# A change to a kernel

A Trainium2 kernel in Tile. Each change is traced through the code before it is run; then its result is given, and at the end why.

## The inputs

From the reference program:

~~~python
D_MODEL = 1024
BATCH = 1
SEQ = 1024
DEPTH = 1
GRID_W = 64
CTX_LEN = 256
HEAD_DIM = 64
NA_HEADS = 8
NA_WIDTH = NA_HEADS * HEAD_DIM
NA_WIN_H = 8
NA_WIN_W = 16
HY_WIDTH = D_MODEL // 2
HY_ORDER = 2
HY_SHORT = 3
HY_EMB = 33
HY_BANDS = (HY_EMB - 1) // 2
HY_FFN = 64
HY_FAST_DECAY = 0.3
HY_SLOW_DECAY = 1.5
HY_TARGET = 1e-2
HY_FILTER_SCALE = 0.008
HY_PROJ = (HY_ORDER + 1) * HY_WIDTH
FFN_HIDDEN = -(-(8 * D_MODEL) // (3 * 256)) * 256
N_MOD = 6
ROPE_THETA = 10000.0
RMS_EPS = 1e-6
NEG_INF = -1e30
IN_SPLITS = (NA_WIDTH, 2 * NA_WIDTH, 3 * NA_WIDTH, 3 * NA_WIDTH + HY_WIDTH,
             3 * NA_WIDTH + 2 * HY_WIDTH, 3 * NA_WIDTH + HY_PROJ, 3 * NA_WIDTH + HY_PROJ + D_MODEL)
IN_WIDTH = 3 * NA_WIDTH + HY_PROJ + 2 * D_MODEL
kernel_name = 'hybrid_na_hyena_dit_block'
_drawn_inputs = setup_inputs
def setup_inputs(seed: int = 0) -> dict:
    key = jax.random.key(seed)
    ks = jax.random.split(key, 32)
    f32 = jnp.float32
    def nrm(k, shape, scale):
        return jax.random.normal(k, shape, f32) * scale
    return {
        'x': nrm(ks[0], (BATCH, SEQ, D_MODEL), 1.0),
        'c': nrm(ks[1], (BATCH, D_MODEL), 1.0),
        'ctx': nrm(ks[2], (BATCH, CTX_LEN, D_MODEL), 1.0),
        'c_ctx': nrm(ks[3], (D_MODEL,), 1.0),
        'w_ada': nrm(ks[4], (DEPTH, D_MODEL, N_MOD * D_MODEL), D_MODEL ** -0.5),
        'b_ada': nrm(ks[5], (DEPTH, N_MOD * D_MODEL), 0.02),
        'norm1_g': 1.0 + nrm(ks[6], (DEPTH, D_MODEL), 0.02),
        'norm2_g': 1.0 + nrm(ks[7], (DEPTH, D_MODEL), 0.02),
        'w_in': nrm(ks[8], (DEPTH, D_MODEL, IN_WIDTH), D_MODEL ** -0.5),
        'na_rpb': nrm(ks[9], (DEPTH, NA_HEADS, 2 * NA_WIN_H - 1, 2 * NA_WIN_W - 1), 0.1),
        'hy_conv_w': nrm(ks[10], (DEPTH, HY_SHORT, HY_PROJ), HY_SHORT ** -0.5),
        'hy_conv_b': nrm(ks[11], (DEPTH, HY_PROJ), 0.02),
        'hy_ffn_w1': nrm(ks[12], (DEPTH, HY_EMB, HY_FFN), HY_EMB ** -0.5),
        'hy_ffn_b1': nrm(ks[13], (DEPTH, HY_FFN), 0.1),
        'hy_ffn_w2': nrm(ks[14], (DEPTH, HY_FFN, HY_FFN), HY_FFN ** -0.5),
        'hy_ffn_b2': nrm(ks[15], (DEPTH, HY_FFN), 0.1),
        'hy_sin_freq': 1.0 + nrm(ks[16], (DEPTH, HY_FFN), 0.05),
        'hy_ffn_w3': nrm(ks[17], (DEPTH, HY_FFN, 2 * HY_ORDER * HY_WIDTH), HY_FILTER_SCALE),
        'hy_bias': nrm(ks[18], (DEPTH, HY_ORDER, HY_WIDTH), 0.2),
        'w_na_o': nrm(ks[19], (DEPTH, NA_WIDTH, D_MODEL), NA_WIDTH ** -0.5),
        'w_hy_o': nrm(ks[20], (DEPTH, HY_WIDTH, D_MODEL), HY_WIDTH ** -0.5),
        'w_out': nrm(ks[21], (DEPTH, D_MODEL, D_MODEL), D_MODEL ** -0.5),
        'ffn_w1': nrm(ks[22], (DEPTH, D_MODEL, FFN_HIDDEN), D_MODEL ** -0.5),
        'ffn_w3': nrm(ks[23], (DEPTH, D_MODEL, FFN_HIDDEN), D_MODEL ** -0.5),
        'ffn_w2': nrm(ks[24], (DEPTH, FFN_HIDDEN, D_MODEL), FFN_HIDDEN ** -0.5),
        'final_g': 1.0 + nrm(ks[25], (D_MODEL,), 0.02),
    }
def setup_inputs(seed=0):
    import zlib
    import numpy as np
    out = dict(_drawn_inputs(seed))
    spreads = {}
    factors = {'norm1_g': 3.081, 'norm2_g': 6.051, 'na_rpb': 8.0, 'final_g': 2.835}
    for name, (base, spread) in spreads.items():
        noise = np.random.default_rng([zlib.crc32(name.encode()), seed]).standard_normal(out[name].shape)
        drawn = base * np.exp(spread * noise) if base else spread * noise
        out[name] = __import__('jax').numpy.asarray(drawn.astype(out[name].dtype))
    for name, factor in factors.items():
        out[name] = (out[name] * factor).astype(out[name].dtype)
    return out
~~~

## The kernel

This version passes the check below. Parts that the changes do not touch are left out, as marked.

~~~python
import math
from contextlib import ExitStack
import numpy as np
import concourse.bass as bass
import concourse.tile as tile
from concourse import mybir
from concourse.masks import make_identity
F32 = mybir.dt.float32
F32R = mybir.dt.float32r
AF = mybir.ActivationFunctionType
ALU = mybir.AluOpType
AX = mybir.AxisListType
PSUM = bass.MemoryType.PSUM
DRAM = bass.MemoryType.DRAM
P = 128
D = 1024
# ... lines 17 to 22 stand in the diff
S2 = math.sqrt(0.5)
RPB_FRONT = 144
RPB_LEN = 784
RPB_LOW = 95
RPB_WIN = 528
CBASE = (0, 8, 24, 32)
COFF = (15, 7, 7, -1)
TWO_PI = 2.0 * math.pi
C1 = 6.28125
C2 = TWO_PI - C1
MAGIC = 12582912.0
PI_LO = float(np.nextafter(np.float32(math.pi), np.float32(0)))
if PI_LO > math.pi:
    PI_LO = float(np.nextafter(np.float32(PI_LO), np.float32(0)))
def _constants():
    f32 = np.float32
# ... lines 39 to 41 left out
    fwd = np.zeros((4, P, 2, 3, P), f32)
    inv = np.zeros((4, P, 2, 3, P), f32)
    for ci, ks in enumerate(CLASSES):
        for j, kk in enumerate(ks):
# ... lines 46 to 49 left out
            fwd[ci, :, j, 0], fwd[ci, :, j, 1], fwd[ci, :, j, 2] = c, s, -s
            inv[ci, :, j, 0], inv[ci, :, j, 1], inv[ci, :, j, 2] = c.T, -s.T, s.T
    out["dft_f"], out["dft_i"] = fwd, inv
    L = T
# ... lines 54 to 59 left out
    out["feat"] = np.ascontiguousarray(np.concatenate([z.T, z[rev].T], 0))
    lo, hi = math.log(1e-2) / 1.5, math.log(1e-2) / 0.3
    deltas = np.abs(np.linspace(lo, hi, 512, dtype=f32))
    dec = np.exp((-t[:, None] * deltas[None, :]).astype(np.float64)).astype(f32) * f32(2.0 ** -10)
    drev = dec[rev].copy()
    drev[0] = 0.0
    both = np.stack([dec, drev], 1).reshape(4, 2, P, 2, 2, 256)
    out["decay"] = np.ascontiguousarray(both.transpose(4, 0, 3, 2, 1, 5)).reshape(2, 4, 2, P, 512)
    tok = np.arange(T)
    rows, cols = (tok // 64).astype(f32), (tok % 64).astype(f32)
    invf = (f32(10000.0) ** (-np.arange(16, dtype=f32) / f32(16))).astype(f32)
    cs, sn = np.zeros((P, T), f32), np.zeros((P, T), f32)
# ... lines 72 to 76 left out
    blk = lambda t: t.reshape(P, 2, 8, 4, 16).transpose(0, 1, 3, 2, 4).reshape(P, T)
# ... lines 78 to 83 left out
    for rb in range(2):
        for r in range(8):
            st = min(max(8 * rb + r - 4, 0), 8) - 4 * rb
            for k in range(12):
                if not st <= k < st + 8:
                    tab[r, 4 * rb:4 * rb + 4, k, :] = NEG
        for cb in range(4):
            for q in range(16):
                st = min(max(16 * cb + q - 8, 0), 48) - CBASE[cb]
                for k in range(32):
                    if not st <= k < st + 16:
# ... lines 95 to 98 left out
def _layout(i):
# ... lines 100 to 104 left out
    out["cc"] = C(np.stack([A("c")[0].reshape(8, P).T, A("c_ctx").reshape(8, P).T], -1))
# ... lines 106 to 108 left out
    out["ng"] = C(np.stack([A("norm1_g")[0].reshape(8, P).T, A("norm2_g")[0].reshape(8, P).T], 1))
# ... lines 110 to 124 left out
    for n, s in (("w_na_o", "wna"), ("w_hy_o", "why")):
        out[s] = C(A(n)[0].reshape(4, P, 8, P).transpose(2, 1, 0, 3)).reshape(8, P, 512)
    out["wout"] = C(A("w_out")[0].reshape(8, P, D))
    for n, s in (("ffn_w1", "w1"), ("ffn_w3", "w3")):
        out[s] = C(A(n)[0].reshape(8, P, NH, P).transpose(2, 1, 0, 3)).reshape(NH, P, D)
    out["w2"] = C(A("ffn_w2")[0].reshape(NH, P, D))
    out["fg"] = C(A("final_g")[None])
    return out
def _merged(*gens):
    live = [[g, n, 0] for g, n in gens]
    while live:
        live.sort(key=lambda e: (e[2] + 0.5) / e[1])
        e = live[0]
        try:
            n = next(e[0])
# ... lines 140 to 147 stand in the diff
class Block:
    def __init__(self, tc, a, out, dump=None):
        self.tc, self.nc, self.a, self.out = tc, tc.nc, a, out
        self.ready = {}
    def split(self, hi, lo, src):
        self.nc.scalar.copy(hi, src)
        self.nc.vector.tensor_sub(lo, src, hi.bitcast(F32))
    def weights(self, pool, src, n=D, tag="w"):
        nc = self.nc
        raw = pool.tile([P, D], F32, tag=tag + "r", name=tag + "r")[:, :n]
        nc.sync.dma_start(raw, src)
        hi = pool.tile([P, D], F32R, tag=tag + "h", name=tag + "h")[:, :n]
        lo = pool.tile([P, D], F32R, tag=tag + "l", name=tag + "l")[:, :n]
        self.split(hi, lo, raw)
        return hi, lo
    def gemm(self, ps, w, x, nk, width=512, pos=0):
        nc = self.nc
        (wh, wl), (xh, xl) = w, x
# ... lines 166 to 172 left out
    def setup(self, pool):
        nc, a = self.nc, self.a
        self.ident = pool.tile([P, P], F32, name="ident")
        make_identity(nc, self.ident)
# ... lines 177 to 193 left out
    def ada_early(self, pool, psf, ps):
        nc = self.nc
        b = pool.tile([P, 512], F32, tag="htmp", name="msb", bufs=3)
        nc.scalar.copy(b[:, 0:256], ps[:, 0:256])
        nc.vector.tensor_copy(b[:, 256:512], ps[:, 256:512])
        pt = psf.tile([P, 512], F32, tag="f", name="ada_t")
        for j in range(4):
            nc.tensor.transpose(pt[:, j * P:(j + 1) * P], b[:, j * P:(j + 1) * P], self.ident)
        v = pt.rearrange("p (k s j w) -> p s w j k", k=4, s=2, j=2)
        cols = lambda t: t.rearrange("p (j k) -> p j k", j=2)
        for w in range(2):
            sh, sc = cols(self.mod1[:, w, 1, :]), cols(self.mod1[:, w, 0, :])
            nc.vector.tensor_tensor(sh, v[:, 0, w], cols(self.bcol[:, 0, :]), op=ALU.add)
            nc.vector.tensor_tensor(sc, v[:, 1, w], cols(self.bcol[:, 1, :]), op=ALU.add)
            nc.vector.scalar_tensor_tensor(sc, sc, 1.0, cols(self.ng[:, 0, :]), op0=ALU.add, op1=ALU.mult)
# ... lines 209 to 215 left out
    def modulated(self, pool, psf, xs, n, mod, hi, lo):
        nc = self.nc
        for k in range(8):
            pt = psf.tile([P, 512], F32, tag="f", name="hT_ps")
            for j in range(n):
                nc.tensor.transpose(pt[:, j * P:(j + 1) * P], xs[j][:, k * P:(k + 1) * P], self.ident)
# ... lines 222 to 229 left out
    def hidden(self, pool, wpool, mp, hid, w3, hT, hcT, psf):
# ... lines 231 to 233 left out
        ps = psf.tile([P, 512], F32, tag="f", name="ada_ps")
        def load(j):
            x = pool.tile([P, D], F32, tag="x", name="x", bufs=10)
            nc.sync.dma_start(x, a["x"][j * P:(j + 1) * P, :] if j < 8 else a["ctx"][(j - 8) * P:(j - 7) * P, :])
            xs.append(x)
# ... lines 239 to 245 left out
        for k in range(8):
# ... lines 247 to 251 left out
            if k == 0:
                self.filter_hidden(mp, hid, psf)
            if 1 <= k < 5:
                load(k - 1)
            if k == 5:
                self.ready[4] = self.weights(wpool, a["w_in"][4])
        normed(0, 4, "rstd1")
        self.ada_early(pool, psf, ps)
        self.ready[5] = self.weights(wpool, a["w_in"][5])
        for j in range(4, 10):
            load(j)
        nc.gpsimd.dma_start(w3, a["fw3"])
        self.modulated(pool, psf, xs[0:4], 4, self.mod1[:, 0], hT[0][:, :, 0:512], hT[1][:, :, 0:512])
        normed(4, 6, "rstd1b")
        self.modulated(pool, psf, xs[4:8], 4, self.mod1[:, 0], hT[0][:, :, 512:T], hT[1][:, :, 512:T])
        self.modulated(pool, psf, xs[8:], 2, self.mod1[:, 1], hcT[0], hcT[1])
    def filter_hidden(self, pool, hid, psf):
# ... lines 269 to 271 left out
        z = pool.tile([66, T], F32, name="feat")
# ... lines 273 to 280 left out
        h1 = pool.tile([P, T], F32, name="fh1")
        for w, src, b, dst in ((w1, z, 0, h1), (w2, h1, 1, hid)):
            arg = pool.tile([P, T], F32, tag="farg", name="farg", bufs=1)
            kf = pool.tile([P, T], F32, tag="fkf", name="fkf", bufs=1)
            for h in range(2):
                sl = slice(h * 512, (h + 1) * 512)
                ps = psf.tile([P, 512], F32, tag="f", name="mlp_ps")
                nc.tensor.matmul(ps, w, src[:, sl], start=True, stop=True)
                nc.vector.tensor_scalar(arg[:, sl], ps, col[:, b:b + 1], col[:, 2:3], op0=ALU.add, op1=ALU.mult)
            nc.vector.tensor_scalar(kf, arg, 1.0 / TWO_PI, MAGIC, op0=ALU.mult, op1=ALU.add)
            nc.vector.tensor_scalar(kf, kf, MAGIC, None, op0=ALU.subtract)
            nc.vector.scalar_tensor_tensor(arg, kf, -C1, arg, op0=ALU.mult, op1=ALU.add)
            nc.vector.scalar_tensor_tensor(arg, kf, -C2, arg, op0=ALU.mult, op1=ALU.add)
            nc.vector.tensor_scalar(arg, arg, PI_LO, -PI_LO, op0=ALU.min, op1=ALU.max)
            nc.scalar.activation(dst, arg, AF.Sin)
    def filters(self, pool, psf, hid, w3):
        nc, a = self.nc, self.a
        for hf in range(2):
# ... lines 299 to 317 stand in the diff
                                               op0=ALU.mult, op1=ALU.add)
                x = pool.tile([P, 4, 2, 256], F32, tag="v8", name="fx")
                nc.vector.tensor_add(x[:, :, 0, :], v[1][:, :, 0, :], v[1][:, :, 1, :])
# ... lines 321 to 334 stand in the diff
        def level2(kappa, w):
            be = math.pi * (2 * kappa + 1) / 8
            t, g = math.tan(be), math.cos(be)
            x = pool.tile([P, 2, 2, 256], F32, tag="t4", name="x2")
            nc.vector.scalar_tensor_tensor(x[:, :, 0, :], w[:, 2:4, 1, :], t, w[:, 2:4, 0, :], op0=ALU.mult, op1=ALU.add)
            nc.vector.scalar_tensor_tensor(x[:, :, 1, :], w[:, 2:4, 0, :], -t, w[:, 2:4, 1, :], op0=ALU.mult, op1=ALU.add)
            fl = lambda u: u.rearrange("p a b c -> p (a b c)")
            for k, sg in ((kappa, g), (kappa + 4, -g)):
# ... lines 343 to 352 stand in the diff
            x = pool.tile([P, 2, 256], F32, tag="t2", name="x3", bufs=2)
            nc.vector.scalar_tensor_tensor(x[:, 0], b[:, 1, 1], t, b[:, 1, 0], op0=ALU.mult, op1=ALU.add)
# ... lines 355 to 366 stand in the diff
        nc.tensor.matmul(ps, m[:, 0], v.rearrange("p a b -> p (a b)"), start=True, stop=False)
# ... lines 368 to 374 stand in the diff
        nc.sync.dma_start(u, self.zd[o][hf])
        wp = pool.tile([P, 4, 2, 256], F32, tag="v8", name="wp")
        wm = pool.tile([P, 4, 2, 256], F32, tag="v8", name="wm")
        nc.vector.scalar_tensor_tensor(wp[:, :, 0, :], u[:, 4:8], S2, u[:, 0:4], op0=ALU.mult, op1=ALU.add)
        nc.scalar.mul(wp[:, :, 1, :], u[:, 4:8], -S2)
        nc.vector.scalar_tensor_tensor(wm[:, :, 0, :], u[:, 4:8], -S2, u[:, 0:4], op0=ALU.mult, op1=ALU.add)
        nc.scalar.mul(wm[:, :, 1, :], u[:, 4:8], S2)
        es = {}
        wk = {}
# ... lines 384 to 390 stand in the diff
                uv = us[j].rearrange("p (a b) -> p a b", a=2)
                t1 = pool.tile([P, 2, 256], F32, tag="t1", name="t1", bufs=1)
                t2 = pool.tile([P, 2, 256], F32, tag="t1b", name="t2", bufs=1)
                nc.vector.tensor_tensor(t1, uv, ks[:, 0:1, :].broadcast_to((P, 2, 256)), op=ALU.mult)
                nc.vector.tensor_tensor(t2, uv, ks[:, 1:2, :].broadcast_to((P, 2, 256)), op=ALU.mult)
# ... lines 396 to 402 stand in the diff
        def combine(ci, pb, bp):
            k = CLASSES[ci][0]
            e = pool.tile([P, 2, 2, 256], F32, tag="b", name="e", bufs=4)
            al = math.pi * (2 * k + 1) / 16
            t = math.tan(al)
            nc.vector.tensor_add(e[:, 0].rearrange("p a b -> p (a b)"), pb, bp)
            d = pool.tile([P, 2, 256], F32, tag="t2", name="d3", bufs=2)
            nc.vector.tensor_sub(d.rearrange("p a b -> p (a b)"), pb, bp)
            nc.vector.scalar_tensor_tensor(e[:, 1, 0], d[:, 1], -t, d[:, 0], op0=ALU.mult, op1=ALU.add)
            nc.vector.scalar_tensor_tensor(e[:, 1, 1], d[:, 0], t, d[:, 1], op0=ALU.mult, op1=ALU.add)
            es[k] = (e, math.cos(al))
            if ci % 2:
                kap = k - 4
                (ea, ca), (eb, cb) = es.pop(kap), es.pop(k)
                w = pool.tile([P, 4, 2, 256], F32, tag="v8", name="wk")
                d = pool.tile([P, 2, 2, 256], F32, tag="t4", name="d2")
                nc.vector.tensor_scalar_mul(ea[:, 1], ea[:, 1], ca)
                nc.vector.tensor_add(w[:, 0], ea[:, 0], eb[:, 0])
                nc.vector.tensor_sub(d[:, 0], ea[:, 0], eb[:, 0])
                nc.vector.scalar_tensor_tensor(w[:, 1], eb[:, 1], cb, ea[:, 1], op0=ALU.mult, op1=ALU.add)
                nc.vector.scalar_tensor_tensor(d[:, 1], eb[:, 1], -cb, ea[:, 1], op0=ALU.mult, op1=ALU.add)
                be = math.pi * (2 * kap + 1) / 8
                t = math.tan(be)
# ... lines 426 to 441 stand in the diff
        y = pool.tile([P, 8, 256], F32, tag="v8", name="yo")
        nc.vector.tensor_scalar_mul(w0[:, 2:4], w0[:, 2:4], c0)
        nc.vector.tensor_add(y[:, 0:2], w0[:, 0:2, 0, :], w2[:, 0:2, 0, :])
        nc.vector.scalar_tensor_tensor(y[:, 2:4], w2[:, 2:4, 0, :], c2, w0[:, 2:4, 0, :], op0=ALU.mult, op1=ALU.add)
        nc.vector.tensor_sub(fl(w0[:, 0:2]), fl(w0[:, 0:2]), fl(w2[:, 0:2]))
        nc.vector.scalar_tensor_tensor(fl(w0[:, 2:4]), fl(w2[:, 2:4]), -c2, fl(w0[:, 2:4]), op0=ALU.mult, op1=ALU.add)
        nc.vector.tensor_sub(y[:, 4:8], w0[:, :, 0, :], w0[:, :, 1, :])
        nc.vector.tensor_tensor(y[:, 0:4], y[:, 0:4], hx[:, 0:4], op=ALU.mult)
# ... lines 450 to 476 stand in the diff
            w = self.ready.pop(f)
            if i + 1 < len(chunks) and chunks[i + 1] not in self.ready:
                with self.tc.high_priority():
                    self.ready[chunks[i + 1]] = self.weights(wpool, self.a["w_in"][chunks[i + 1]])
            st = self.stg.tile([P, T], F32, tag="o", name="proj")
            ps = []
            for h in range(2):
                sl = slice(h * 512, (h + 1) * 512)
                ps.append(psg.tile([P, 512], F32, tag="g", name="in_ps"))
                self.gemm(ps[h], w, hT, 8, 512, h * 512)
                if f < 4:
                    nc.scalar.mul(st[:, sl].rearrange("p (c r i) -> p c r i", c=4, r=8),
                                  ps[h].rearrange("p (r c i) -> p c r i", r=8, c=4), 0.125)
                elif f < 12:
                    nc.scalar.copy(st[:, sl], ps[h])
                elif f < 24:
                    j = f - 12
                    c0, c1, c2, cb = (self.cw[:, j, n:n + 1] for n in range(4))
                    nc.scalar.activation(st[:, sl], ps[h], AF.Identity, bias=cb, scale=c1)
                    def tap(d0, d1, src, c):
                        nc.vector.scalar_tensor_tensor(st[:, d0:d1], src, c, st[:, d0:d1], op0=ALU.mult, op1=ALU.add)
                    if h == 0:
                        tap(1, 512, ps[0][:, 0:511], c0)
                        tap(0, 511, ps[0][:, 1:512], c2)
                    else:
                        tap(512, 513, ps[0][:, 511:512], c0)
                        tap(513, T, ps[1][:, 0:511], c0)
                        tap(511, T - 1, ps[1], c2)
# ... lines 505 to 514 stand in the diff
            elif f < 12:
                turn.append((st, 8, self.vd.rearrange("(n p) c -> p n c", p=P)[:, :, (f - 8) * P:(f - 7) * P]))
            elif f < 24:
                g, cc = j // 4, j % 4
                turn.append((st, 8, (self.zd[0] if g == 0 else self.hxd[g - 1])[cc // 2][:, :, (cc % 2) * P:(cc % 2 + 1) * P]))
# ... lines 520 to 526 stand in the diff
                else:
                    turn.append((sc, 2, self.vcd.rearrange("(n p) c -> p n c", p=P)[:, :, (f - 8) * P:(f - 7) * P]))
            yield
    def attention(self, pool, kpool, prep, pss, pst, psy):
        nc, a = self.nc, self.a
        rope = [kpool.tile([P, T], F32, name=f"rope{j}") for j in range(4)]
        for j in range(4):
            nc.sync.dma_start(rope[j], a["rope"][j])
        hot = kpool.tile([P, P], F32R, name="hot")
        nc.gpsimd.dma_start(hot, a["hot"])
        mask = kpool.tile([P, 2, 384], F32R, name="mask")
        nc.gpsimd.dma_start(mask, a["mask"])
        vg = self.vd.rearrange("(r c) f -> r c f", c=64)
        nbias = 3
        bias = [kpool.tile([P, 640], F32, name=f"bias{i}") for i in range(nbias)]
        for b in bias:
            nc.vector.memset(b[:, 0:256], 0.0)
        swap = [i ^ 16 for i in range(32)]
        tiles = {}
        def prepare(pr):
# ... lines 547 to 555 left out
            tl["kr"] = [prep.tile([P, T], F32R, tag=n, name=n, bufs=2) for n in ("krh", "krl")]
            x = prep.tile([P, 512], F32, tag="raw", name="kcraw", bufs=3)
            nc.sync.dma_start(x[:, 0:TC], self.kcd[pr])
            tl["kc"] = [prep.tile([P, TC], F32R, tag=n, name=n, bufs=2) for n in ("kch", "kcl")]
            self.split(*tl["kc"], x[:, 0:TC])
            for h in range(2):
                sl = slice(512 * h, 512 * h + 512)
                for nm, src in (("k", self.qkd[4 + pr]), ("q", self.qkd[pr])):
                    x = prep.tile([P, 512], F32, tag="raw", name=nm + "raw", bufs=3)
                    nc.sync.dma_start(x, src[:, sl])
                    s = prep.tile([P, 512], F32, tag="shuf", name="shuf", bufs=2)
                    nc.vector.stream_shuffle(s, x, swap)
                    if nm == "q":
                        q = [prep.tile([P, 512], F32R, tag=n, name=n, bufs=3) for n in ("qh", "ql")]
                        self.split(*q, x)
                        tl["q"].append(q)
# ... lines 572 to 575 left out
                    if nm == "q":
                        q = [prep.tile([P, 512], F32R, tag=n, name=n, bufs=3) for n in ("qrh", "qrl")]
                        self.split(*q, x)
                        tl["qr"].append(q)
# ... lines 580 to 583 left out
        def scores(it, pr, rb, cb, hh):
# ... lines 585 to 593 left out
            kc = [t[b:b + 64] for t in tl["kc"]]
            ps = pss.tile([P, T], F32, tag="s", name="s_ps")
# ... lines 596 to 599 left out
            for i, (qq, kk) in enumerate(((1, 0), (0, 1), (0, 0))):
                nc.tensor.matmul(nb, qs[qq], kw[kk], start=False, stop=(i == 2))
            for i, (qq, kk) in enumerate(((1, 0), (0, 1), (0, 0))):
                nc.tensor.matmul(cx, qc[qq], kc[kk], start=(i == 0), stop=(i == 2))
# ... lines 604 to 611 left out
        def turn(pe):
            pt = pst.tile([P, T], F32, tag="t", name="pt_ps")
            for c in range(5):
                nc.tensor.transpose(pt[:, c * P:(c + 1) * P], pe[:, c * P:(c + 1) * P], self.ident)
            pts = pool.tile([P, 640], F32, tag="pts", name="pts", bufs=4)
            nc.scalar.copy(pts, pt[:, 0:640])
            return pts
        yrow = {}
        def values(pts, pr, rb, cb):
# ... lines 621 to 628 left out
            if rb == 0 and cb == 0:
                yrow[0] = pool.tile([P, T], F32, tag="yrow", name="yrow", bufs=2)
            dst = yrow[0].rearrange("p (r c) -> p r c", c=64)[:, 8 * rb:8 * rb + 8, 16 * cb:16 * cb + 16]
            nc.scalar.copy(dst, yp[:, 0:P].rearrange("p (r c) -> p r c", c=16))
# ... lines 633 to 636 left out
        yield
        one, two = {}, {}
        for it in range(len(items) + 4):
# ... lines 640 to 644 left out
            if 0 <= j < len(items):
                two[j] = turn(one.pop(j))
            j = it - 3
            if 0 <= j < len(items) and j % 2:
                values((two.pop(j - 1), two.pop(j)), *items[j][:3])
            if it % 2:
                yield
    def hyena_out(self, pool, wo, ps1):
        nc, a = self.nc, self.a
        yh = [pool.tile([P, 4, T], F32R, name=n, bufs=1) for n in ("yhh", "yhl")]
        for c in range(4):
            for h in range(2):
                sl = slice(h * 512, (h + 1) * 512)
                raw = pool.tile([P, 512], F32, tag="g", name="yhraw")
                nc.sync.dma_start(raw, self.yhd[c][:, sl])
                self.split(yh[0][:, c, sl], yh[1][:, c, sl], raw)
        yield
        for f in range(8):
            w = self.weights(wo, a["why"][f], 512, "wf")
            for h in range(2):
                sl = slice(h * 512, (h + 1) * 512)
                ps = ps1.tile([P, 512], F32, tag="f", name="hy_ps")
                self.gemm(ps, w, yh, 4, 512, h * 512)
                g = pool.tile([P, 512], F32, tag="g", name="ghy")
                nc.sync.dma_start(g, self.gd[8 + f][:, sl])
                nc.vector.tensor_tensor(g, ps, g, op=ALU.mult)
                nc.gpsimd.dma_start(self.hyd[f][:, sl], g)
                yield
    def ada_sums(self, pool):
        nc, a = self.nc, self.a
        for part in range(2, 6):
            acc = pool.tile([P, D], F32, tag="aacc", name="aacc", bufs=1)
            nc.vector.memset(acc, 0.0)
            nc.sync.dma_start(acc[0:1, :], a["b_ada"][0:1, part * D:(part + 1) * D])
            for k in range(8):
# ... lines 680 to 686 stand in the diff
        for h in range(2):
            sl = slice(h * 512, (h + 1) * 512)
            acc = pool.tile([P, 512], F32, tag="acc", name="acc")
            nc.sync.dma_start(acc, self.accd[part][:, sl])
            ps = psf.tile([P, 512], F32, tag="f", name="al_ps")
            if gate is not None:
                nc.tensor.matmul(ps, self.ones, acc, start=True, stop=True)
                nc.scalar.copy(gate[:, sl], ps)
                continue
            for k in range(4):
                nc.tensor.matmul(ps[:, 2 * k:2 * k + 2], acc[:, k * P:(k + 1) * P], self.ones[:, 0:2],
                                 start=True, stop=True)
            src = ps[:, 0:8].rearrange("p (k t) -> p k t", t=2)[:, :, 0]
            ks = slice(4 * h, 4 * h + 4)
            if part == 3:
                nc.vector.tensor_copy(self.mod2[:, 1, ks], src)
            else:
                nc.vector.scalar_tensor_tensor(self.mod2[:, 0, ks], src, 1.0, self.ng[:, 1, ks],
                                               op0=ALU.add, op1=ALU.mult)
        yield
    def run(self):
        tc, nc, a = self.tc, self.nc, self.a
        with ExitStack() as top:
            E = top.enter_context
            cpool = E(tc.tile_pool(name="const", bufs=1))
            dr = E(tc.tile_pool(name="scratch", bufs=1, space=DRAM))
            dt = lambda n, s: dr.tile(list(s), F32, name=n)
            self.spec = [[[[dt(f"spec{o}{h}{c}{j}", (P, 512)) for j in range(2)] for c in range(4)]
                          for h in range(2)] for o in range(2)]
            self.zd = [[dt(f"z{o}{h}", (P, 8, 256)) for h in range(2)] for o in range(2)]
            self.hxd = [[dt(f"hx{o}{h}", (P, 8, 256)) for h in range(2)] for o in range(2)]
            self.yhd = [dt(f"yh{c}", (P, T)) for c in range(4)]
            self.qkd = [dt(f"qk{c}", (P, T)) for c in range(8)]
            self.kcd = [dt(f"kc{c}", (P, TC)) for c in range(4)]
            self.vd = dt("vtok", (T, 512))
            self.vcd = dt("vctok", (TC, 512))
            self.yad = [dt(f"ya{c}", (P, T)) for c in range(4)]
            self.hyd = [dt(f"hyo{c}", (P, T)) for c in range(8)]
            self.accd = {j: dt(f"acc{j}", (P, D)) for j in range(2, 6)}
            self.gd = [dt(f"gate{c}", (P, T)) for c in range(16)]
            self.setup(cpool)
            with ExitStack() as s1:
                E1 = s1.enter_context
                hpool = E1(tc.tile_pool(name="hT", bufs=1))
# ... lines 731 to 737 stand in the diff
                w3 = fpool0.tile([P, D], F32, name="fw3")
                hcT = [fpool0.tile([P, 8, TC], F32R, name=n) for n in ("hcTh", "hcTl")]
                with tc.tile_pool(name="mlp", bufs=1, side="right") as mp:
# ... lines 741 to 758 stand in the diff
                g1 = gp.tile([P, D], F32, name="g1")
                g2 = gp.tile([P, D], F32, name="g2")
                wf = E3(tc.tile_pool(name="wf", bufs=2))
                with ExitStack() as s4:
                    E4 = s4.enter_context
                    pss = E4(tc.tile_pool(name="pss", bufs=2, space=PSUM))
                    pst = E4(tc.tile_pool(name="pst", bufs=1, space=PSUM))
                    psy = E4(tc.tile_pool(name="psy", bufs=1, space=PSUM))
                    ps1 = E4(tc.tile_pool(name="ps1", bufs=1, space=PSUM))
                    kp = E4(tc.tile_pool(name="attk", bufs=1, side="right"))
                    pp = E4(tc.tile_pool(name="prep", bufs=2, side="right"))
                    ap = E4(tc.tile_pool(name="att", bufs=2))
                    hp = E4(tc.tile_pool(name="hyo", bufs=2))
                    lp = E4(tc.tile_pool(name="adal2", bufs=1))
                    def late():
                        for part, g in ((2, g1), (3, None), (4, None), (5, g2)):
                            yield from self.ada_late(lp, ps1, part, g)
                    _merge((self.attention(ap, kp, pp, pss, pst, psy), 35), (self.hyena_out(hp, wf, ps1), 17), (late(), 4))
                psf = E3(tc.tile_pool(name="psf3", bufs=8, space=PSUM))
                xpool = E3(tc.tile_pool(name="x1", bufs=1))
                x1 = [xpool.tile([P, D], F32, name=f"x1_{j}") for j in range(8)]
                with tc.tile_pool(name="w4b", bufs=3, side="right") as mp:
                    with tc.tile_pool(name="w4", bufs=2, side="right") as wp:
                        last = self.mix(wp, wf, mp, psf, g1, x1)
                    hp = E3(tc.tile_pool(name="h2", bufs=1))
                    h2 = [[hp.tile([P, 8, 512], F32R, name=f"h2{h}{n}") for n in "hl"] for h in range(2)]
                    with tc.tile_pool(name="n5", bufs=2) as np_:
                        for half in range(2):
# ... lines 787 to 789 left out
                            if half == 0:
                                self.ready["w1"] = self.weights(wf, a["w1"][0], D, "wf")
                                self.ready["w3"] = self.weights(wf, a["w3"][0], D, "wf")
                self.ffn(s3, wf, psf, g2, x1, h2)
    def mix(self, wp, wo, mp, psf, g1, x1):
        nc, a = self.nc, self.a
        ya = [wp.tile([P, 4, T], F32R, name=n, bufs=1) for n in ("yah", "yal")]
        for c in range(4):
            raw = wp.tile([P, T], F32, tag="yaraw", name="yaraw", bufs=4)
# ... lines 799 to 802 left out
        for f in range(8):
            wn = self.weights(wo, a["wna"][f], 512, "wf")
            raw = wp.tile([P, D], F32, tag="wor4", name="wor", bufs=2)
# ... lines 806 to 809 left out
            m = [mp.tile([P, T], F32R, tag=t, name=t) for t in ("mh", "ml")]
            for h in range(2):
# ... lines 812 to 814 left out
                ga = wp.tile([P, 2, 512], F32, tag="gate", name="gate")
# ... lines 816 to 820 left out
            gs.append((m, w))
# ... lines 822 to 843 left out
    def second_norm(self, np_, psf, x1, half, h2):
# ... lines 845 to 847 left out
        for jj in range(4):
            t = np_.tile([P, D], F32, tag="xn", name="xn", bufs=4)
            nc.scalar.activation(t, x1[4 * half + jj], AF.Square, accum_out=ssq[:, jj:jj + 1])
            xn.append(t)
# ... lines 852 to 855 left out
    def ffn(self, s3, wf, psf, g2, x1, h2):
        tc, nc, a = self.tc, self.nc, self.a
        wp = s3.enter_context(tc.tile_pool(name="w6", bufs=2))
        fg = wp.tile([P, D], F32, name="fg", bufs=1)
# ... lines 860 to 862 left out
        for c in range(NH):
            wa = self.ready.pop("w1", None) or self.weights(wf, a["w1"][c], D, "wf")
            wb = self.ready.pop("w3", None) or self.weights(wf, a["w3"][c], D, "wf")
            raw = wp.tile([P, D], F32, tag="w2r", name="w2r", bufs=1)
            nc.sync.dma_start(raw, a["w2"][c])
            nc.vector.tensor_tensor(raw, raw, g2, op=ALU.mult)
            w2 = [wp.tile([P, D], F32R, tag=t, name=t, bufs=G) for t in ("w2h", "w2l")]
            self.split(w2[0], w2[1], raw)
            g = [wp.tile([P, T], F32R, tag=t, name=t, bufs=G + 1) for t in ("gh", "gl")]
            for h in range(2):
# ... lines 873 to 875 left out
                pb = psf.tile([P, 512], F32, tag="f", name="b_ps")
                self.gemm(pb, wb, h2[h], 8)
                t = wp.tile([P, 512], F32, tag="silu", name="silu")
                nc.scalar.activation(t, pa, AF.Silu)
                nc.vector.tensor_tensor(t, pb, t, op=ALU.mult)
                self.split(g[0][:, sl], g[1][:, sl], t)
            gs.append((g, w2))
            if len(gs) < G:
                continue
            for j in range(8):
                self.rows(psf, x1[j], gs, j, "w2_ps")
                if c == NH - 1:
                    ssq = wp.tile([P, 1], F32, tag="ssq3", name="ssq3")
                    junk = wp.tile([P, D], F32, tag="w2r", name="junk3", bufs=1)
                    nc.scalar.activation(junk, x1[j], AF.Square, accum_out=ssq)
                    r = self.rstd(wp, ssq, 1, "rstd3")
# ... lines 892 to 896 left out
        self.pool, self.bufs = pool, bufs
    def tile(self, shape, dtype, tag, name, bufs=None):
        return self.pool.tile(shape, dtype, tag=tag, name=name, bufs=bufs or self.bufs.get(tag))
def program(nc, shapes):
    args = {n: nc.dram_tensor(f"in_{n}", s, F32, kind="ExternalInput").ap() for n, s in shapes.items()}
    out = nc.dram_tensor("out_y", (T, D), F32, kind="ExternalOutput").ap()
    with tile.TileContext(nc) as tc:
        Block(tc, args, out).run()
def kernel(**inputs):
    import concourse.bacc as bacc
    from concourse.bass_utils import run_bass_kernel_spmd
# ... lines 908 to 911 left out
    return np.asarray(r.results[0]["out_y"]).reshape(1, T, D)
~~~

## The check

Each version is built for the chip and then run in the instruction-level simulator with its race detector on. The run must end, and the outputs must be finite and agree with the reference within bounds. A version can fail by a data race, a semaphore race, a deadlock, NaN or inf, wrong values, a read of memory that it has not written, or a refusal by the build. The simulator fills memory that was never written with NaN and refuses most reads of bytes that still belong to an earlier tile. Tile gives a tile its slot at its first write; tiles of one tag take their slots in the order in which the code first writes them, while other ready work may be reordered; a deadlock over slots is found when the kernel is built.

## Change 1, to the kernel above

~~~diff
--- before.py
+++ after.py
@@ -17,6 +17,7 @@
 T = 1024
 TC = 256
 NH = 22
+SIDE = 360
 EPS = 1e-6
 NEG = -1e30
 CLASSES = ((0, 7), (4, 3), (2, 5), (6, 1))
@@ -140,8 +141,9 @@
         except StopIteration:
             live.remove(e)
             continue
-        e[2] += 1 if n is None else n
-        yield
+        n = 1 if n is None else n
+        e[2] += n
+        yield n
 def _merge(*gens):
     for _ in _merged(*gens):
         pass
@@ -299,19 +301,19 @@
             for o in range(2):
                 v = [pool.tile([P, 4, 2, 256], F32, tag="v8", name="fv") for _ in range(2)]
                 c0 = o * 512 + hf * 256
-                for n2 in range(8):
-                    if n2 % 2 == 0:
-                        for j in range(2):
-                            dec = pool.tile([P, 512], F32, tag="dec", name="dec", bufs=2)
-                            nc.sync.dma_start(dec, a["decay"][hf, n2 // 2, j])
-                            ps = psf.tile([P, 512], F32, tag="f", name="filt_ps")
-                            for n in range(2):
-                                nc.tensor.matmul(ps[:, n * 256:(n + 1) * 256],
-                                                 hid[64 * j:64 * j + 64, (n2 + n) * P:(n2 + n + 1) * P],
-                                                 w3[64 * j:64 * j + 64, c0:c0 + 256], start=True, stop=True)
-                            i = n2 % 4
-                            nc.vector.tensor_tensor(v[n2 // 4][:, i:i + 2, j, :], ps.rearrange("p (n c) -> p n c", n=2),
-                                                    dec.rearrange("p (n c) -> p n c", n=2), op=ALU.mult)
+                for n2 in range(0, 8, 2):
+                    for j in range(2):
+                        dec = pool.tile([P, 512], F32, tag="dec", name="dec", bufs=2)
+                        nc.sync.dma_start(dec, a["decay"][hf, n2 // 2, j])
+                        ps = psf.tile([P, 512], F32, tag="f", name="filt_ps")
+                        for n in range(2):
+                            nc.tensor.matmul(ps[:, n * 256:(n + 1) * 256],
+                                             hid[64 * j:64 * j + 64, (n2 + n) * P:(n2 + n + 1) * P],
+                                             w3[64 * j:64 * j + 64, c0:c0 + 256], start=True, stop=True)
+                        i = n2 % 4
+                        nc.vector.tensor_tensor(v[n2 // 4][:, i:i + 2, j, :], ps.rearrange("p (n c) -> p n c", n=2),
+                                                dec.rearrange("p (n c) -> p n c", n=2), op=ALU.mult)
+                    yield 1.3
                 b = pool.tile([1, 256], F32, tag="hb", name="hb", bufs=1)
                 nc.sync.dma_start(b, a["hbias"][0:1, o, hf, :])
                 nc.vector.scalar_tensor_tensor(v[0][0:1, 0, 0, :], b, 2.0 ** -10, v[0][0:1, 0, 0, :],
@@ -321,14 +323,18 @@
                 nc.vector.tensor_sub(x[:, :, 1, :], v[1][:, :, 1, :], v[1][:, :, 0, :])
                 fl = lambda t: t.rearrange("p a b c -> p (a b c)")
                 nc.vector.scalar_tensor_tensor(fl(v[1]), fl(x), S2, fl(v[0]), op0=ALU.mult, op1=ALU.add)
+                yield 4.6
                 nc.vector.scalar_tensor_tensor(fl(x), fl(x), -S2, fl(v[0]), op0=ALU.mult, op1=ALU.add)
-                yield
-                for ci, us in self.forward(pool, psf, v[1], x):
-                    for j in range(2):
-                        k = pool.tile([P, 512], F32, tag="ks", name="ks", bufs=3)
-                        nc.scalar.copy(k, us[j])
-                        nc.sync.dma_start(self.spec[o][hf][ci][j], k)
-                    yield
+                parts, spectra = self.forward(pool, psf, v[1], x)
+                for ci in range(5):
+                    if ci:
+                        for j, us in enumerate(spectra()):
+                            k = pool.tile([P, 512], F32, tag="ks", name="ks", bufs=3)
+                            nc.scalar.copy(k, us)
+                            nc.sync.dma_start(self.spec[o][hf][ci - 1][j], k)
+                    if ci < 4:
+                        parts()
+                        yield 5.4 if ci % 2 == 0 else 1.9
     def forward(self, pool, psf, wp, wm):
         nc = self.nc
         bs = {}
@@ -343,10 +349,13 @@
                 b = pool.tile([P, 2, 2, 256], F32, tag="b", name="b", bufs=4)
                 nc.vector.scalar_tensor_tensor(fl(b), fl(x), sg, fl(w[:, 0:2]), op0=ALU.mult, op1=ALU.add)
                 bs[k] = b
-        level2(0, wp)
-        for ci, (k, kc) in enumerate(CLASSES):
-            if ci == 2:
-                level2(2, wm)
+        classes = list(range(4))
+        queue = []
+        def parts():
+            ci = classes.pop(0)
+            if ci % 2 == 0:
+                level2(ci, wm if ci else wp)
+            k = CLASSES[ci][0]
             b = bs[k]
             al = math.pi * (2 * k + 1) / 16
             t, g = math.tan(al), math.cos(al)
@@ -355,12 +364,14 @@
             nc.vector.scalar_tensor_tensor(x[:, 1], b[:, 1, 0], -t, b[:, 1, 1], op0=ALU.mult, op1=ALU.add)
             m = pool.tile([P, 2, 3, P], F32, tag="mat", name="matf")
             nc.sync.dma_start(m, self.a["dft_f"][ci])
-            us = []
             for j in range(2):
                 av = pool.tile([P, 2, 256], F32, tag="a", name="a")
                 nc.vector.scalar_tensor_tensor(av, x, -g if j else g, b[:, 0], op0=ALU.mult, op1=ALU.add)
-                us.append(self.dft(psf, m[:, j], av))
-            yield ci, us
+                queue.append((m[:, j], av))
+        def spectra():
+            for _ in range(2):
+                yield self.dft(psf, *queue.pop(0))
+        return parts, spectra
     def dft(self, psf, m, v):
         nc = self.nc
         ps = psf.tile([P, 512], F32, tag="f", name="dft_ps")
@@ -368,7 +379,7 @@
         nc.tensor.matmul(ps[:, 0:256], m[:, 1], v[:, 1], start=False, stop=False)
         nc.tensor.matmul(ps[:, 256:512], m[:, 2], v[:, 0], start=False, stop=True)
         return ps
-    def conv(self, pool, psf, o, hf):
+    def conv(self, pool, psf, psg, o, hf):
         nc = self.nc
         fl = lambda t: t.rearrange("p a b c -> p (a b c)")
         u = pool.tile([P, 8, 256], F32, tag="v8", name="u")
@@ -384,7 +395,7 @@
         def product(ci, us):
             m = pool.tile([P, 2, 3, P], F32, tag="mat", name="mati")
             nc.sync.dma_start(m, self.a["dft_i"][ci])
-            pb = []
+            ys = []
             for j in range(2):
                 ks = pool.tile([P, 2, 256], F32, tag="k", name="k")
                 nc.sync.dma_start(ks, self.spec[o][hf][ci][j])
@@ -396,7 +407,10 @@
                 y = pool.tile([P, 2, 256], F32, tag="y", name="y")
                 nc.vector.tensor_sub(y[:, 0], t1[:, 0], t2[:, 1])
                 nc.vector.tensor_add(y[:, 1], t1[:, 1], t2[:, 0])
-                pb.append(self.dft(psf, m[:, j], y))
+                ys.append((m[:, j], y))
+            return ys
+        def inverse(ys):
+            pb = [self.dft(psf, *y) for y in ys]
             bp = pool.tile([P, 512], F32, tag="bp", name="bp")
             nc.scalar.copy(bp, pb[1])
             return pb[0], bp
@@ -426,16 +440,24 @@
                 nc.vector.scalar_tensor_tensor(w[:, 2:4, 0, :], d[:, :, 1, :], -t, d[:, :, 0, :], op0=ALU.mult, op1=ALU.add)
                 nc.vector.scalar_tensor_tensor(w[:, 2:4, 1, :], d[:, :, 0, :], t, d[:, :, 1, :], op0=ALU.mult, op1=ALU.add)
                 wk[kap] = (w, math.cos(be))
-        us, pbs = {}, {}
-        fwd = self.forward(pool, psf, wp, wm)
-        for st in range(6):
+        us, ys, pbs = {}, {}, {}
+        parts, spectra = self.forward(pool, psf, wp, wm)
+        for st in range(7):
+            n = 0
+            if 1 <= st < 5:
+                us[st - 1] = list(spectra())
+            if 2 <= st < 6:
+                pbs[st - 2] = inverse(ys.pop(st - 2))
+            if st >= 3:
+                combine(st - 3, *pbs.pop(st - 3))
+                n += 2 if st % 2 else 7
             if st < 4:
-                ci, us[st] = next(fwd)
+                parts()
+                n += 1.9 if st % 2 else 5.4
             if 1 <= st < 5:
-                pbs[st - 1] = product(st - 1, us.pop(st - 1))
-            if st >= 2:
-                combine(st - 2, *pbs.pop(st - 2))
-            yield 2.8
+                ys[st - 1] = product(st - 1, us.pop(st - 1))
+                n += 4
+            yield n
         hx = pool.tile([P, 8, 256], F32, tag="v8", name="hx")
         nc.sync.dma_start(hx, self.hxd[o][hf])
         (w0, c0), (w2, c2) = wk[0], wk[2]
@@ -450,27 +472,29 @@
         nc.vector.scalar_tensor_tensor(y[:, 4:8], y[:, 4:8], S2, hx[:, 4:8], op0=ALU.mult, op1=ALU.mult)
         if o == 0:
             nc.gpsimd.dma_start(self.zd[1][hf], y)
-        else:
-            for c in range(2):
-                st = self.stg.tile([P, T], F32, tag="o", name="yhT")
-                for h in range(2):
-                    ps = psf.tile([P, 512], F32, tag="f", name="yh_ps")
-                    for n in range(4):
-                        nc.tensor.transpose(ps[:, n * P:(n + 1) * P], y[:, 4 * h + n, c * P:(c + 1) * P], self.ident)
-                    nc.scalar.copy(st[:, h * 512:(h + 1) * 512], ps)
-                nc.gpsimd.dma_start(self.yhd[2 * hf + c], st)
-        yield 2.8
-    def tokens(self, psf, src, n, dst):
+            yield 7
+            return
+        yield 7
+        for c in range(2):
+            st = self.stg.tile([P, T], F32, tag="o", name="yhT")
+            for h in range(2):
+                ps = psg.tile([P, 512], F32, tag="c", name="yh_ps", bufs=1)
+                for n in range(4):
+                    nc.tensor.transpose(ps[:, n * P:(n + 1) * P], y[:, 4 * h + n, c * P:(c + 1) * P], self.ident)
+                nc.scalar.copy(st[:, h * 512:(h + 1) * 512], ps)
+            nc.gpsimd.dma_start(self.yhd[2 * hf + c], st)
+        yield 0.1
+    def tokens(self, psg, src, n, dst):
         nc = self.nc
         for h in range((n + 3) // 4):
             m = min(4, n - 4 * h)
-            ps = psf.tile([P, 512], F32, tag="f", name="tm_ps")
+            ps = psg.tile([P, 512], F32, tag="c", name="tm_ps", bufs=1)
             for j in range(m):
                 nc.tensor.transpose(ps[:, j * P:(j + 1) * P], src[:, (4 * h + j) * P:(4 * h + j + 1) * P], self.ident)
             st = self.stg.tile([P, 4, P], F32, tag="tm", name="tm")
             nc.scalar.copy(st[:, :m].rearrange("p a b -> p (a b)"), ps[:, :m * P])
             nc.gpsimd.dma_start(dst[:, 4 * h:4 * h + m], st[:, :m])
-    def project(self, chunks, wpool, psg, psf, hT, hcT):
+    def project(self, chunks, wpool, psg, hT, hcT):
         nc = self.nc
         turn = []
         for i, f in enumerate(chunks):
@@ -505,10 +529,10 @@
                 else:
                     nc.scalar.activation(st[:, sl], ps[h], AF.Sigmoid)
             if 4 <= f < 12:
-                pc = psf.tile([P, 512], F32, tag="f", name="ctx_ps")
+                pc = psg.tile([P, 512], F32, tag="c", name="ctx_ps", bufs=1)
                 self.gemm(pc[:, 0:TC], w, hcT, 8, TC)
             for t in turn:
-                self.tokens(psf, *t)
+                self.tokens(psg, *t)
             turn = []
             if f < 8:
                 nc.gpsimd.dma_start(self.qkd[f], st)
@@ -520,7 +544,7 @@
             else:
                 nc.gpsimd.dma_start(self.gd[f - 24], st)
             if 4 <= f < 12:
-                sc = self.stg.tile([P, TC], F32, tag="oc", name="projc", bufs=1)
+                sc = self.stc.tile([P, TC], F32, tag="oc", name="projc")
                 nc.scalar.copy(sc, pc[:, 0:TC])
                 if f < 8:
                     nc.gpsimd.dma_start(self.kcd[f - 4], sc)
@@ -680,7 +704,7 @@
                 w = pool.tile([P, D], F32, tag="wal", name="wal", bufs=1)
                 nc.sync.dma_start(w, a["w_ada"][k, :, part * D:(part + 1) * D])
                 nc.vector.scalar_tensor_tensor(acc, w, self.cs[:, k, 0:1], acc, op0=ALU.mult, op1=ALU.add)
-                yield
+                yield 1.2
             nc.gpsimd.dma_start(self.accd[part], acc)
     def ada_late(self, pool, psf, part, gate):
         nc = self.nc
@@ -731,7 +755,7 @@
                 hT = [hpool.tile([P, 8, T], F32R, name=n) for n in ("hTh", "hTl")]
                 wpool = E1(tc.tile_pool(name="w", bufs=2))
                 psg = E1(tc.tile_pool(name="psg", bufs=2, space=PSUM))
-                psf = E1(tc.tile_pool(name="psf", bufs=6, space=PSUM))
+                psf = E1(tc.tile_pool(name="psf", bufs=5, space=PSUM))
                 first = ExitStack()
                 fpool0 = first.enter_context(tc.tile_pool(name="filt0", bufs=1, side="right"))
                 hid = fpool0.tile([P, T], F32, name="hid")
@@ -741,18 +765,19 @@
                     with tc.tile_pool(name="x0", bufs=1, side="right") as xp:
                         self.hidden(xp, wpool, mp, hid, w3, hT, hcT, psf)
                 self.stg = E1(tc.tile_pool(name="stg", bufs=2))
+                self.stc = first.enter_context(tc.tile_pool(name="stc", bufs=2, side="right"))
                 def side():
                     with tc.tile_pool(name="filt", bufs=3, side="right") as fp:
                         fgen = self.filters(_Bufs(fp, t4=1, mat=2, a=2, b=4), psf, hid, w3)
-                        yield from _merged((fgen, 20), (self.ada_sums(fp), 32))
+                        yield from _merged((fgen, 97), (self.ada_sums(fp), 39))
                     first.close()
                     with tc.tile_pool(name="conv", bufs=4, side="right") as cp:
                         cp = _Bufs(cp, t4=2, bp=2)
                         for o in range(2):
                             for hf in range(2):
-                                yield from self.conv(cp, psf, o, hf)
+                                yield from self.conv(cp, psf, psg, o, hf)
                 order = list(range(4, 24)) + list(range(4)) + list(range(24, 40))
-                _merge((side(), 124), (self.project(order, wpool, psg, psf, hT, hcT), 40))
+                _merge((side(), SIDE), (self.project(order, wpool, psg, hT, hcT), 40))
             with ExitStack() as s3:
                 E3 = s3.enter_context
                 gp = E3(tc.tile_pool(name="gates", bufs=1))
~~~

### Trace

1. Hunks in order.
 - `SIDE = 360`: a Python weight.
 - `_merged`: now yields `n`.
 - `filters`: flattened loop, numeric yields, consumes `parts, spectra`; tags `dec`, `f`, `v8`, `ks`.
 - `forward`: a generator becomes two closures; tags `t4`, `b`, `t2`, `mat`, `a`.
 - `conv`: `product` and `inverse` are split; seven stages; tags `y`, `mat`, `bp`, `f`; the output transposes move to `psg` tag `c`.
 - `tokens`, `project`: `f` becomes `psg` tag `c`, `bufs=1`; `oc` moves from `stg` to `stc` (2 slots).
 - `ada_sums`: yields 1.2.
 - `run`: `psf` goes from 6 to 5; `stc` joins the `first` stack; weights 97, 39 and SIDE.

2. PSUM size. `psg` holds `g` with 2 banks and `c` with 1; `psf` holds 5. The sum is 8 banks of 2 KiB, which the Trainium skill's PSUM page gives as the total per partition. Each `[P, 512]` fp32 tile is exactly one bank.

3. Order inside `forward`. `parts` pops 0,1,2,3. `level2(ci, wm if ci else wp)` gives `level2(0, wp)` and `level2(2, wm)`, as before. `CLASSES[ci][0]` is 0,4,2,6; `bs` gets 0 and 4, then 2 and 6. Every `bs[k]` is written before its read.

4. `filters` consumption. Trip ci=0: `parts()` queues two `av`. Trip 1: `spectra()` runs two `dft`, written to `spec[o][hf][0]`, then `parts()` for class 1. Trip 4: spectra of class 3, no `parts`. Tag `a` has 2 slots: both are read before the next two are written. `mat` needs at most the old and new matrix, and has 2. Tag `v8` has 3: `v[0]` is last read by the `x` rewrite, `v[1]` by `level2(0)`, `x` by `level2(2)`; none waits on the next trip's tiles. All spec writes precede any conv in code.

5. Does `conv` fit five `f` banks?
 - st=1: us(0), 2 banks, consumed by `product(0)` in the same stage.
 - st=2: us(1) 2, pb(0) 2; `pb[1]` is copied to `bp` at once, `pb[0]` stays for the next stage.
 - st=3: pb[0](0), us(2) 2, pb(1) 2: five.
 - st=4: pb[0](1), us(3) 2, pb(2) 2: five.
 - st=5: pb[0](2) and pb(3) 2. st=6: combine(3) only.
 If pb[1](1) had to wait for the bank of pb[0](0), the releaser is `combine(0)`, later in code. That needs `e`, the fifth `b` tile, whose slot can be that of `b` for k=0, done at st=0; `d3` follows three finished `x3`; bp(0) exists already. Nothing there waits on pb(1), so no cycle arises.

6. Other conv tags. `mat` has 4: matf(st) and mati(st-1) are live into st+1, where two more are written after the reads. `a` and `y` have 4, with two live. `bp` has 2: bp(2) at st=4 follows combine(0) at st=3. `b`: four forward tiles, then `e` 5 to 8 at st=3,4,5,6; k=6 of the forward is read in `parts` at st=3, and e8 comes at st=6 after e0, e4 were popped. `v8` keeps its first-write order u, wp, wm, wk0, wk2, hx, yo on 4 slots; each of these finds an earlier tile already finished.

7. Can the single `c` bank lock? In `project` f=9, `pc` is written, then `tokens` of st(8) and sc(8) want `c`, while `nc.scalar.copy(sc, pc[:, 0:TC])` stands after them. The first transpose waits for that copy; the copy needs an `oc` slot. sc(8) is still held, since its tokens are behind the same bank. With one `oc` slot this would be a cycle; `self.stc` has `bufs=2`, and sc(7) is freed by its DMA to `kcd`. At f=10, sc(8) was drained in iteration 9, so sc(10) has room. f=11 is alike; f=12 has no `pc` and drains sc(11). Tag `o`: st(8) and st(9) are both live, two slots, and st(10) follows st(8)'s tokens. That closes the loop question.

8. `yh_ps` in `c`, with `yhT` in tag `o`. The danger is a st(f) still pending in `turn` whose tokens come behind `yh_ps`. Pending tokens end when f=0 (index 20) drains st(23). Weights: filter part per trip 4×1.3+4.6+5.4+1.9+5.4+1.9=24.4, times 4 = 97.6; ada 32×1.2=38.4; total 136. One conv: 5.4+5.9+9.4+7.9+11+2+7+7=55.6. The first `yh_ps` comes near 136+2×55.6+55.6=302.8 of 360, about project chunk 33. `turn` is then empty, and the project's `o` tiles are freed by DMA alone.

9. Do conv's DRAM reads come after their writes in code? Conv starts at 136/360×40, about 15 chunks, f=18 reached. `zd[0][0]` needs f=12,13, drained by f=14. `zd[0][1]` needs f=14,15. `hxd[0][0]` (f=16,17) is read near side 178, about chunk 20, after f=18 drained it. `hxd[0][1]` (f=18,19) is read later still. `hxd[1]` (f=20..23) is read near side 300, well after index 20. `zd[1]` comes from conv o=0. No unwritten read.

10. `first.close()` now also closes `stc`. It runs at side 136, about chunk 15; the last `oc` use and last `hcT` use are at f=12 or before, index 8. Right-side nesting is filt0, stc, filt; `filt` leaves first, then `stc`, then filt0. Last in, first out holds.

11. Space, KiB, excluding the unchanged `const`. Filter phase: hT 64, w 24, stg 12, filt0 24, stc 2, filt (v8 24, dec 4, hb 1, t4 4, b 16, t2 4, mat 6, a 4, ks 6, aacc 4, wal 4 = 77): 203, that is 207,872 bytes. Conv phase before the change: 64+24+13 plus (v8 32, t4 8, b 16, t2 4, mat 12, a 8, k 8, t1 and t1b 4, y 8, bp 4 = 104) = 205, or 209,920 bytes, which was accepted. Conv after is 204. The new peak of 204 lies below the accepted 205.

12. Operands. `product` reads `us[j]` from PSUM with `ks` in SBUF; `combine` reads `pb` from PSUM and `bp` from SBUF; one PSUM tensor per VectorE instruction, as the Trainium skill's PSUM page requires. The transposes keep their fp32 shapes. `hidden` with five `f` banks holds `ada_ps` plus short-lived tiles; some of its lines are left out and nothing is concluded from those.

13. Weighing. No fault was reached. The riskiest access is `tm_ps` sharing one bank with an unread `pc`; `self.stc` with `bufs=2` closes it. Next is the exact fit of five banks in conv, closed by `combine` not depending on the newer tiles. The forecast is a pass, with slot behaviour as the remaining doubt.

Verdict before the run: it passes the check (chance of passing: 86 in 100).

### Result

The version passed the check.

## Why change 1 passed

A near version deadlocked:

~~~text
DeadlockException: Deadlock detected!
Tile tm_ps_1380 (needed by I-1381, InstMatmult from kernel.py::493) is waiting for a slot of tag 'c' of pool 'psg' (bufs=1); all of that tag's slots are held by ctx_ps_1355.
Tile wh_1602 (needed by I-1604, InstTensorCopy from kernel.py::155) is waiting for a slot of tag 'wh' (without tag= or offset=, a tile's tag is its name) of pool 'w' (bufs=2); all of that tag's slots are held by wh_1298, wh_1435.
Tile projc_1402 (needed by I-1403, InstTensorCopy from kernel.py::548) is waiting for a slot of tag 'oc' of pool 'stg' (bufs=1); all of that tag's slots are held by projc_1252.
[cut]
~~~

From that version to this one:

~~~diff
--- before.py
+++ after.py
@@ -545,5 +545,5 @@
                 nc.gpsimd.dma_start(self.gd[f - 24], st)
             if 4 <= f < 12:
-                sc = self.stg.tile([P, TC], F32, tag="oc", name="projc", bufs=1)
+                sc = self.stc.tile([P, TC], F32, tag="oc", name="projc")
                 nc.scalar.copy(sc, pc[:, 0:TC])
                 if f < 8:
@@ -766,4 +766,5 @@
                         self.hidden(xp, wpool, mp, hid, w3, hT, hcT, psf)
                 self.stg = E1(tc.tile_pool(name="stg", bufs=2))
+                self.stc = first.enter_context(tc.tile_pool(name="stc", bufs=2, side="right"))
                 def side():
                     with tc.tile_pool(name="filt", bufs=3, side="right") as fp:
~~~

The place most likely to break is the single `c` bank. In `project`, `ctx_ps` is written to it, then `self.tokens(psg, *t)` asks for it again as `tm_ps`, and only afterwards does `nc.scalar.copy(sc, pc[:, 0:TC])` read the bank out. The copy must therefore not depend on those tokens.

At f=9 the pending turn holds st(8) and sc(8). The lines `sc = self.stc.tile([P, TC], F32, tag="oc", name="projc")` and `name="stc", bufs=2` give sc(9) its own slot while sc(8) waits, so the copy runs, the bank is freed and the tokens follow.

In the near version `oc` has `bufs=1`. Its message names the cycle: `tm_ps_1380` waits for `c`, held by `ctx_ps_1355`; `projc_1402` waits for `oc`, held by `projc_1252`. The code closes it: the held `projc` is released only by transposes behind `tm_ps`. Likely this is f=9. The wait of `wh_1602` is likely downstream.

The kernel before the change also had `oc` with one slot, but there `ctx_ps` and `tm_ps` shared tag `f` of `psf` with six banks, so the tokens could take another bank. The deciding rule, a slot returns only after its tile's last access, here a read, comes from code and message.

On a chip. No chip run of this version is shown, and a pass in the simulator leaves that open.

The trace in hindsight. Step 7 decided it: it found the one-slot `oc` cycle through the `c` bank and the two-slot line that breaks it, and the near version's message shows that cycle.

Step 9 is false in one number: "read near side 178". The `hx` load follows the last stage's `yield n`, so the count is 136 + 48.6 = 184.6, about chunk 20.5. Its conclusion stands, since f=18 (index 14) has already drained f=17.

The other sums recount: 8 banks, 24.4, 55.6, 302.8, 203 KiB and 205 KiB. Step 12 set aside left-out lines of `hidden`; the pass settles that five `f` banks suffice there and in `conv`.

To carry over. When a change moves several PSUM tiles onto one single-slot tag, list for each holder the copy that frees it, and check that this copy's destination slot is not itself waiting on a later user of the same bank.
